# A change to a kernel

A Trainium2 kernel in raw Bass. Each change is traced through the code before it is run; then its result is given, and at the end why.

## The inputs

From the reference program:

~~~python
D_MODEL = 1024
BATCH = 1
SEQ = 256
DEPTH = 2
CTX_LEN = 256
GRID_W = 64
N_HEADS = 8
HEAD_DIM = 64
ATT_W = N_HEADS * HEAD_DIM
WIN_ROWS = 8
WIN_COLS = 16
HY_W = 512
HY_ORDER = 2
HY_SHORT = 3
HY_EMB = 33
HY_BANDS = (HY_EMB - 1) // 2
HY_FILT = 64
HY_DECAY_TARGET = 1e-2
HY_FAST_PCT = 0.3
HY_SLOW_PCT = 1.5
HY_MAX_DECAY = math.log(HY_DECAY_TARGET) / HY_FAST_PCT
HY_MIN_DECAY = math.log(HY_DECAY_TARGET) / HY_SLOW_PCT
HY_DECAY_SHIFT = 0.05
PROJ_W = 3 * ATT_W + 3 * HY_W + 2 * D_MODEL
D_FF = 2816
N_EXPERTS = 8
TOP_K = 2
N_DENSE = (DEPTH + 1) // 2
N_MOE = DEPTH // 2
N_MOD = 6
EPS = 1e-6
kernel_name = "hybrid_na_hyena_moe_dit_block"
_drawn_inputs = setup_inputs
def setup_inputs(seed: int = 0) -> dict:
    key = jax.random.key(seed)
    ks = jax.random.split(key, 32)
    f32 = jnp.float32
    def nrm(k, shape, s):
        return s * jax.random.normal(k, shape, f32)
    D = D_MODEL
    return {
        'x': nrm(ks[0], (BATCH, SEQ, D), 1.0),
        'c': nrm(ks[1], (BATCH, D), 1.0),
        'ctx': nrm(ks[2], (BATCH, CTX_LEN, D), 1.0),
        'c_ctx': nrm(ks[3], (D,), 1.0),
        'w_mod': nrm(ks[4], (DEPTH, D, N_MOD * D), 0.5 * D ** -0.5),
        'b_mod': nrm(ks[5], (DEPTH, N_MOD * D), 0.02),
        'norm1_g': 1.0 + nrm(ks[6], (DEPTH, D), 0.02),
        'norm2_g': 1.0 + nrm(ks[7], (DEPTH, D), 0.02),
        'w_in': nrm(ks[8], (DEPTH, D, PROJ_W), D ** -0.5),
        'rpb': nrm(ks[9], (DEPTH, N_HEADS, 2 * WIN_ROWS - 1, 2 * WIN_COLS - 1), 0.1),
        'hy_conv_w': nrm(ks[10], (DEPTH, HY_SHORT, 3 * HY_W), HY_SHORT ** -0.5),
        'hy_conv_b': nrm(ks[11], (DEPTH, 3 * HY_W), 0.02),
        'hy_w1': nrm(ks[12], (DEPTH, HY_EMB, HY_FILT), HY_EMB ** -0.5),
        'hy_b1': nrm(ks[13], (DEPTH, HY_FILT), 0.1),
        'hy_w2': nrm(ks[14], (DEPTH, HY_FILT, HY_FILT), HY_FILT ** -0.5),
        'hy_b2': nrm(ks[15], (DEPTH, HY_FILT), 0.1),
        'hy_w3': nrm(ks[16], (DEPTH, HY_FILT, HY_ORDER * HY_W), 0.05 * HY_FILT ** -0.5),
        'hy_freq': 1.0 + nrm(ks[17], (DEPTH, 2, HY_FILT), 0.02),
        'hy_bias': nrm(ks[18], (DEPTH, HY_ORDER, HY_W), 0.5),
        'w_pa': nrm(ks[19], (DEPTH, ATT_W, D), ATT_W ** -0.5),
        'w_pb': nrm(ks[20], (DEPTH, HY_W, D), HY_W ** -0.5),
        'w_o': nrm(ks[21], (DEPTH, D, D), D ** -0.5),
        'ffn_w1': nrm(ks[22], (N_DENSE, D, D_FF), D ** -0.5),
        'ffn_w3': nrm(ks[23], (N_DENSE, D, D_FF), D ** -0.5),
        'ffn_w2': nrm(ks[24], (N_DENSE, D_FF, D), D_FF ** -0.5),
        'moe_router': nrm(ks[25], (N_MOE, D, N_EXPERTS), D ** -0.5),
        'moe_w1': nrm(ks[26], (N_MOE, N_EXPERTS, D, D_FF), D ** -0.5),
        'moe_w3': nrm(ks[27], (N_MOE, N_EXPERTS, D, D_FF), D ** -0.5),
        'moe_w2': nrm(ks[28], (N_MOE, N_EXPERTS, D_FF, D), D_FF ** -0.5),
        'final_g': 1.0 + nrm(ks[29], (D,), 0.02),
    }
def setup_inputs(seed=0):
    import zlib
    import numpy as np
    out = dict(_drawn_inputs(seed))
    spreads = {}
    factors = {'norm1_g': 6.966,
     'norm2_g': 15.917,
     'rpb': 48.185,
     'hy_conv_b': 8.0,
     'hy_b1': 3.435,
     'hy_b2': 2.899,
     'hy_freq': 8.0,
     'final_g': 8.87}
    for name, (base, spread) in spreads.items():
        noise = np.random.default_rng([zlib.crc32(name.encode()), seed]).standard_normal(out[name].shape)
        drawn = base * np.exp(spread * noise) if base else spread * noise
        out[name] = __import__('jax').numpy.asarray(drawn.astype(out[name].dtype))
    for name, factor in factors.items():
        out[name] = (out[name] * factor).astype(out[name].dtype)
    return out
~~~

## The kernel

This version passes the check below. Parts that the changes do not touch are left out, as marked.

~~~python
import math
from contextlib import ExitStack
import numpy as np
import concourse.bass as bass
from concourse import mybir
F32 = mybir.dt.float32
R32 = mybir.dt.float32r
U32 = mybir.dt.uint32
ALU = mybir.AluOpType
ACT = mybir.ActivationFunctionType
AX = mybir.AxisListType.X
P = 128
D = 1024
DK = D // P
L = 256
TOK = 2 * L
# ... lines 17 to 19 left out
HEADS, HD = 8, 64
GRID, WIN = 64, 16
# ... lines 22 to 24 left out
NE = 8
BLK = 256
# ... lines 27 to 32 left out
NEG = -1e30
# ... lines 34 to 40 stand in the diff
SMALL_AT = {name: sum(c for _, c in SMALL[:i]) for i, (name, _) in enumerate(SMALL)}
N_SMALL = sum(c for _, c in SMALL)
POS_AT, FW1_AT, FW2_AT, FB_AT, N_MLP = 0, 256, 384, 448, 452
MOD_U, U_U, QKV_U, MERGE_U, WO_U, UP_U, DOWN_U = 24, 6, 6, 16, 4, 22, 16
MRING = 4
MCH = 48
MTRIPS = MOD_U // MRING
MODB, MTB = 4, 5
# ... lines 49 to 51 left out
SHIFT1, SCALE1, GATE1, SHIFT2, SCALE2, GATE2 = range(6)
# ... lines 53 to 57 left out
CAP, GRP = 96, 32
# ... lines 59 to 65 left out
SHORT = (1, 4, 7)
LONG_FROM = len(SHORT)
GATHERS = ((0, 1), (2, 3, 4), (5, 6, 7))
GATHER_STEPS = (4, 8, 8)
# ... lines 70 to 92 left out
def build(nc, t, out):
    base, n_units = unit_bases()
    top = ExitStack()
    with top:
        def sem(name):
            return top.enter_context(nc.semaphore(name))
# ... lines 99 to 107 left out
        X = sb(top, "x_residual", [P, DK, TOK])
# ... lines 109 to 114 left out
        ident = part_of("ident")
# ... lines 116 to 122 left out
        place_key, place_at, short_from = part_of("place_key"), part_of("place_at"), part_of("short_from")
        router = part_of("moe_router", "p (k e) -> p k e", k=DK)
        ones = sb(top, "ones", [P, P])
        eps = sb(top, "eps", [P, 1])
        unused = sb(top, "unused", [P, 1])
        svec = sb(top, "svec", [P, DK, P // MRING])
        mod = sb(top, "modulation", [P, 2 * MCH, 2])
        na1 = sb(top, "norm1_scale", [P, DK, 2])
        na2 = sb(top, "norm2_scale", [P, DK, 2])
        rs = sb(top, "rms", [P, TOK])
        mrow = rs[:, 0:BLK]
        sq = sb(top, "squares", [P, 2, TOK])
        act1 = sb(top, "filter_act", [P, L + 1])
        lone = sb(top, "lone_taps", [P, 8])
        PS = top.enter_context(nc.psum_tensor("psum", [P, 8, 512], F32))
        st = ExitStack()
        raw = sb(st, "raw_units", [P, 2, 2048])
        WH = sb(st, "units_hi", [P, 2, 2048], R32)
        WL = sb(st, "units_lo", [P, 2, 2048], R32)
        m1 = ExitStack()
        mring = sb(m1, "mod_units", [P, MRING, 2048])
# ... lines 144 to 148 left out
        HL = sb(st, "h_lo", [P, DK, TOK], R32)
# ... lines 150 to 167 left out
        def mod_rows(l, i):
            return mrow if l or 2 <= i < LATE_TRIP else mrow0[:]
# ... lines 170 to 193 left out
        bias = place("att_bias", 52, [P, HEADS, 6 * GRID])
        mask = place("att_mask", 64, [P, 6 * GRID])
        S = place("scores", 75, [P, 2, TOK])
# ... lines 197 to 203 left out
        MH = place("merged_hi", 51, [P, DK, TOK], R32)
        ML = place("merged_lo", 67, [P, DK, TOK], R32)
        part = place("hyena_part", 28, [P, DK, TOK])
# ... lines 207 to 214 left out
        def at(name, kb, shape, dt=F32):
            with ExitStack() as here:
                if kb:
                    sb(here, "gap_" + name, [P, int(kb * 256)])
                return sb(here, name, shape, dt)
        ering = [at(f"expert_units{n}", kb, [P, 2048]) for n, kb in enumerate(SLOTS_KB)]
        HTH = at("moe_h_tokens_hi", 32, [P, 2, D], R32)
        HTL = at("moe_h_tokens_lo", 40, [P, 2, D], R32)
        tri = at("before", 124, [P, P])
        iot = at("iota", 124.5, [P, ROUNDS * CAP])
        logits = at("logits", 126.5, [P, 2, NE])
# ... lines 226 to 230 left out
        msk = at("chosen", 127.0625, [P, 2, NE])
        wex = at("expert_weight", 127.125, [P, 2, NE])
        over = at("overflow", 127.1875, [P, NE])
        overi = at("overflow_flag", 127.25, [P, NE], mybir.dt.int32)
        rank = at("rank", 127.3125, [P, 2, NE])
# ... lines 236 to 242 stand in the diff
        gate_rows = at("gate2_rows", 141.5, [P, D])
        final_rows = at("final_rows", 145.5, [P, D])
# ... lines 245 to 253 left out
        key = at("place_keys", 162.0, [P, NE])
        place_of = at("places", 162.03125, [P, NE])
        order_f = at("expert_order_f", 162.0625, [P, NE])
        order_i = at("expert_order", 162.09375, [P, NE], mybir.dt.int32)
        rank_at = at("rank_by_place", 162.125, [P, 2, NE])
        late = at("rank_is_late", 162.1875, [P, 2, NE])
# ... lines 260 to 265 stand in the diff
        consts_in = sem("consts_in")
# ... lines 267 to 273 left out
        unit_done = sem("unit_done")
        evac = sem("evac")
# ... lines 276 to 282 left out
        md_pe = sem("md_pe")
        md_row, md_tr, md_out = sem("md_row"), sem("md_turn"), sem("md_out")
        setup_done = sem("setup_done")
        f_pe, f_po, f_ac, f_dv = (sem("f_" + s) for s in ("pe", "po", "ac", "dv"))
        n_sq, n_pe, n_rt = sem("n_sq"), sem("n_pe"), sem("n_rt")
        n_add = sem("n_add")
        n_t, n_hi, n_lo = sem("n_t"), sem("n_hi"), sem("n_lo")
# ... lines 290 to 302 left out
        o_ready = sem("o_ready")
# ... lines 304 to 309 stand in the diff
        p_sel = sem("p_sel")
        e_in = [sem(f"e_in{n}") for n in range(RING)]
        e_use, e_silu, e_mid, e_t = (sem("e_" + s) for s in ("use", "silu", "mid", "turned"))
        z_d, e_y = sem("z_down"), sem("e_out")
        y_gated, y_high, y_low, sc_pe, sc_ev = (sem("scatter_" + s) for s in ("gated", "hi", "lo", "pe", "ev"))
        x_pe, x_act, x_dve, gate_ready = (sem("x_" + s) for s in ("turned", "act", "dve", "gate_diag"))
        p_tr, p_selT = sem("p_tr"), sem("p_selT")
        rows_sent, row_ready, final_in = (sem("row_" + s) for s in ("sent", "index", "final"))
        row_in = [[sem(f"row_in{c_}{j_}") for j_ in range(2)] for c_ in range(2)]
        t_sq, t_sum, t_bias, t_root = (sem("t_" + s) for s in ("sq", "sum", "bias", "root"))
        g_pe, g_act, g_dve = (sem("g_" + s) for s in ("pe", "act", "dve"))
# ... lines 321 to 330 left out
        evb, n = [{}, {}], 0
# ... lines 332 to 337 left out
        att_steps = [[(qc, h) for qc in range(2 * l, 4) for h in range(HEADS)] for l in range(2)]
# ... lines 339 to 345 stand in the diff
            return sq[:, it % 2, 0:L] if q else scaled[:, k, s * L:(s + 1) * L]
# ... lines 347 to 366 left out
        def gather_steps_before(g, i):
            return sum(GATHER_STEPS) * g + sum(GATHER_STEPS[:i])
        def gather_out(i, j):
# ... lines 370 to 381 stand in the diff
            return PS[:, 0, :].rearrange("p (j t) -> p j t", j=2) if l else PS[:, 0:2, :]
# ... lines 383 to 397 left out
            def load(u, s, dst, src):
                sp.dma_start(dst, src).then_inc(raw_in[s], 16)
# ... lines 400 to 507 left out
        def _(pool):
            def load(dst, src, s):
                pool.dma_start(dst, src).then_inc(s, 16)
# ... lines 511 to 528 left out
            for l in range(2):
# ... lines 530 to 548 left out
                for k in range(1, pooled[2 * l + 1]):
                    square_add(2 * l + 1, k)
# ... lines 551 to 558 stand in the diff
                    pool.indirect_dma_start(to[:, c, :], None, expert_rows,
                                            bass.IndirectOffsetOnAxis(ap=row_i[:, 2 * c + j:2 * c + j + 1], axis=0)).then_inc(row_in[c][j], 16)
        @block.scalar
        def _(act):
            A = nc.scalar.activation
# ... lines 564 to 579 left out
            def norm_square(q, k):
                c0 = norm_c0[q]
                if 2 <= k < pooled[q] + 2:
                    act.wait_ge(n_add, adds_before[q] + max(1, k - 2))
                elif 8 * q + k >= 2:
                    act.wait_ge(n_pe, 8 * q + k - 1)
                slot = k % 2
                A(sq[:, slot, c0:TOK], X[:, k, c0:TOK], ACT.Square).then_inc(n_sq, 1)
            def root_table():
                A(unused[:], eps[:, 0:1], ACT.Sqrt)
            def norm_root(q):
                c0 = norm_c0[q]
                act.wait_ge(n_pe, 8 * q + 8)
                A(rs[:, c0:TOK], PS[:, 7, c0:TOK], ACT.Sqrt, bias=eps[:, 0:1], scale=1.0 / D).then_inc(n_rt, 1)
            def norm_hi(q, shift, hh, first=0, count=2 * DK):
                mb = MCH * (q // 2) + shift * DK
                todo = norm_items(q)
                for j in range(first, min(first + count, len(todo))):
                    k, s = todo[j]
                    it = items_before[q] + j
                    act.wait_ge(n_t, it + 1)
                    if q == 0:
                        act.wait_ge(md_out, 2)
                    dst = hh[:, k, 0:L] if q == 3 else hh[:, k, s * L:(s + 1) * L]
                    A(dst, norm_in(q, k, s, it), ACT.Identity,
                      bias=mod[:, mb + k, s:s + 1]).then_inc(n_hi, 1)
# ... lines 606 to 616 left out
            for l in range(2):
# ... lines 618 to 744 left out
                for i in range(4):
# ... lines 746 to 758 left out
                    A(MH[:, 2 * i:2 * i + 2, c0:TOK], sg[:, :, c0:TOK], ACT.Identity, scale=0.5).then_inc(m_hi, 1)
                act.wait_ge(n_lo, items_before[2 * l + 1])
                root_table()
# ... lines 762 to 772 stand in the diff
                    A(srows[:], srows[:], ACT.Silu).then_inc(rows_ready, 1)
# ... lines 774 to 783 left out
                    for m in range(DK):
                        for n in range(2):
                            u = b["down"] + 2 * m + n + 2
                            hi(u, n, u // 2, 11 * P if m < DK - 1 else 2048)
# ... lines 788 to 808 stand in the diff
                    if n:
                        act.wait_ge(e_mid, n)
                    A(sil[:, 0:rounds(g, e), 0:FF_W[r]], up_out(0, FF_W[r])[:, 0:rounds(g, e)], ACT.Silu).then_inc(e_silu, 1)
# ... lines 812 to 815 left out
                def high(e):
                    s, n = scatters_before(g, e), slots(g, e)
                    for i, (a, b) in enumerate(PIECES):
                        act.wait_ge(y_gated, 3 * s + i + 1)
# ... lines 820 to 830 stand in the diff
                        act.wait_ge(p_tr, 4 * g - 3 + q + 1 if g else 1)
                        if g:
                            A(selTs[0:CAP, 2 * q:2 * q + 2, :], PS[0:CAP, 6 + q % 2, :].rearrange("p (e t) -> p e t", e=2), ACT.Copy).then_inc(p_selT, 1)
                        else:
                            A(selT[0:CAP, 0, :], PS[0:CAP, 7, 0:L], ACT.Copy).then_inc(p_selT, 1)
                gathered(0)
# ... lines 837 to 850 stand in the diff
# ... lines 851 to 876 left out
        def _(dve):
# ... lines 878 to 907 left out
            def mod_row(l, i):
                dve.wait_ge(md_pe, MRING * trip(l, i) + MRING)
                V_.tensor_copy(mod_rows(l, i), mod_rows_out(l, i)).then_inc(md_row, 1)
            def mod_out(l, i):
                dve.wait_ge(md_tr, trip(l, i) + 1)
                m = bass.ds(MCH * l + 2 * MRING * CHUNK_AT[i], 2 * MRING)
                turned = mod_turn_out(l, i).rearrange("p (j n x) -> p n j x", j=2, n=MRING)[:, :, :, 0:2]
                TT(mod[:, m, :].rearrange("p (n j) s -> p n j s", j=2), turned,
                   bmod[:, m].rearrange("p (n j) -> p n j", j=2).unsqueeze(3).to_broadcast([P, MRING, 2, 2]),
                   ALU.add).then_inc(md_out, 1)
# ... lines 918 to 937 left out
            def norm_reciprocal(q):
                c0 = norm_c0[q]
                dve.wait_ge(n_rt, q + 1)
                link(V_.reciprocal(rs[:, c0:TOK], rs[:, c0:TOK]))
# ... lines 942 to 977 left out
            for l in range(2):
# ... lines 979 to 1166 left out
                for i in range(4):
# ... lines 1168 to 1177 left out
                    TT(sg[:, :, c0:TOK], sg[:, :, c0:TOK], part[:, 2 * i:2 * i + 2, c0:TOK], ALU.add).then_inc(m_sum, 1)
                    merge_lo(8 + 2 * i + 3)
                    dve.wait_ge(m_hi, 4 * l + i + 1)
                    STT(ML[:, 2 * i:2 * i + 2, c0:TOK], sg[:, :, c0:TOK], 0.5, MH[:, 2 * i:2 * i + 2, c0:TOK].bitcast(F32),
                        ALU.mult, ALU.subtract).then_inc(m_lo, 1)
                for n in range(WO_U):
                    dve.wait_ge(unit_done, b["wo"] + n + 1)
                    for j in range(2):
                        for s in range(l, 2):
                            m = 2 * n + j
                            cols = slice(s * L, (s + 1) * L)
                            last = STT(X[:, m, cols], PS[:, 2 * (n % 2) + j, cols], mod[:, MCH * l + GATE1 * DK + m, s:s + 1],
                                       X[:, m, cols], ALU.mult, ALU.add)
# ... lines 1191 to 1198 stand in the diff
                    mod_row(0, LATE_TRIP)
# ... lines 1200 to 1211 left out
                    for m in range(DK):
# ... lines 1213 to 1225 left out
                        if m == DK - 2:
# ... lines 1227 to 1244 stand in the diff
            for c in range(2):
                last = V_.max_index(ti[:, c, :], tv[:, c, :], logits[:, c, :])
# ... lines 1247 to 1252 left out
            TT(gt[:, :, 0:1], tv[:, :, 1:2], tv[:, :, 0:1], ALU.subtract).then_inc(r_top, 1)
            dve.wait_ge(r_mask, 1)
            link(TS(rank[:], msk[:], -1000.0, 1000.0, ALU.mult, ALU.add))
# ... lines 1256 to 1268 stand in the diff
            by_place(rank_at[:], rank[:])
            link(TT(late[:], rank_at[:], short_from.unsqueeze(1).to_broadcast([P, 2, NE]), ALU.is_ge))
# ... lines 1271 to 1301 left out
            def row_bias_of(n):
# ... lines 1303 to 1311 stand in the diff
            def experts(g):
# ... lines 1313 to 1319 stand in the diff
                    dve.wait_ge(e_use, done_at(g, e, "up3", r))
# ... lines 1321 to 1396 left out
                def added(e, h):
                    s = scatters_before(g, e)
                    for c in range(2):
# ... lines 1400 to 1402 left out
                        STT(XT[:, c, h * 512:(h + 1) * 512], PS[:, 2 * h + c, :], wex[:, c, e:e + 1], XT[:, c, h * 512:(h + 1) * 512],
                            ALU.mult, ALU.add).then_inc(sc_ev, 1)
                def rows_added():
                    for j, rows in enumerate((first_row, second_row)):
# ... lines 1407 to 1417 stand in the diff
                    dve.wait_ge(p_tr, 4 * g - 3)
                for i in range(NE // 2):
                    pair = [P, 2, 2, CAP]
                    TT(sel[:, :, 2 * i:2 * i + 2, :], iot[:, g * CAP:(g + 1) * CAP].unsqueeze(1).unsqueeze(1).to_broadcast(pair),
                       each_expert(rank_at[:, :, 2 * i:2 * i + 2], pair), ALU.is_equal).then_inc(p_sel, 1)
                    if i == 0:
                        if g == 0:
                            tokens_lo(1)
# ... lines 1426 to 1431 stand in the diff
                for e in range(NE):
                    if e:
                        turned(e - 1, 2)
# ... lines 1435 to 1444 stand in the diff
                    turned(e, 1)
# ... lines 1446 to 1467 left out
        def _(pe):
            MM, TR = nc.tensor.matmul, nc.tensor.transpose
            def mm3(o, wh, wl, xh, xl, first, last):
                MM(o, wh, xh, start=first, stop=False)
                MM(o, wh, xl, start=False, stop=False)
                return MM(o, wl, xh, start=False, stop=last)
            def ready(u):
                pe.wait_ge(lo_done, u + 1)
            def cols(s, k, j):
                a = k * BLK + j * P
                return slice(a, a + P)
            def features(s, banks, c0, xh, xl, ks=range(DK), wk=None):
                for j in range(2):
                    for n, k in enumerate(ks):
                        w = n if wk is None else wk + n
                        last = mm3(PS[:, banks + j, c0:TOK], WH[:, s, cols(s, w, j)], WL[:, s, cols(s, w, j)],
                                   xh[:, k, c0:TOK], xl[:, k, c0:TOK], n == 0, n == len(ks) - 1)
                return last
            def norm_sums(q, ks=range(DK)):
                c0 = norm_c0[q]
                for k in ks:
                    if k < pooled[q] - 1:
                        continue
                    if k == pooled[q] - 1:
                        pe.wait_ge(n_add, adds_before[q] + pooled[q] - 1)
                        MM(PS[:, 7, c0:TOK], ones[:], square_sum(q), start=True, stop=False).then_inc(n_pe, pooled[q])
# ... lines 1494 to 1504 stand in the diff
                        pe.wait_ge(m0_in[u], 16 * i)
                    else:
                        pe.wait_ge(m_in[u], 16)
                    for k in range(2 * u, 2 * u + 2):
                        for n in range(MRING):
                            a = k % 2 * D + n * BLK
                            last = MM(mod_rows_out(l, i)[n * rows:(n + 1) * rows], svec[:, k, :],
                                      mslot(l, i, u)[:, a:a + BLK], start=k == 0, stop=k == DK - 1)
                    last.then_inc(md_pe, 1)
            def mod_turn(l, i):
                pe.wait_ge(md_row, trip(l, i) + 1)
                if l or i:
                    pe.wait_ge(md_out, trip(l, i))
                for j in range(2):
                    last = TR(mod_turn_out(l, i)[:, j * P:(j + 1) * P], mod_rows(l, i)[:, j * P:(j + 1) * P], ident)
                last.then_inc(md_tr, 1)
# ... lines 1521 to 1604 left out
            for l in range(2):
# ... lines 1606 to 1783 left out
                for i in range(4):
# ... lines 1785 to 1800 left out
                        pe.wait_ge(g_part, 4 * l + 4)
# ... lines 1802 to 1807 stand in the diff
                    if n == 0:
                        for k in range(DK):
                            if k % 2 == 0:
                                pe.wait_ge(m_lo, 4 * l + 1 + k // 2)
                            for j in range(2):
# ... lines 1813 to 1823 stand in the diff
                    pe.wait_ge(evac, evb[0]["wo"] + WO_U)
                    streamed(1, 0).then_inc(unit_done, 1)
# ... lines 1826 to 1837 left out
                    for m in range(DK):
                        pe.wait_ge(evac, evb[l]["down"] + m - 1)
                        for s in range(2):
# ... lines 1841 to 1848 left out
                            last.then_inc(unit_done, 1)
                            if s == 0 and m:
                                norm_sums(2, [m - 1])
# ... lines 1852 to 1875 stand in the diff
                def gather(i):
                    first, n = GATHERS[i][0], len(GATHERS[i])
                    kp, before = DK // GATHER_STEPS[i], gather_steps_before(g, i)
                    for j in range(GATHER_STEPS[i]):
                        if i == 0 and g == 0 and j == 2:
                            pe.wait_ge(h_ev, 4)
                            pe.wait_ge(h_lo, 4)
                        if j >= 2:
                            pe.wait_ge((g_act, g_dve)[j % 2], (before + j) // 2)
                        elif before:
                            pe.wait_ge((g_act, g_dve)[j], before // 2)
# ... lines 1887 to 1899 left out
                def up(e, kind, r):
# ... lines 1901 to 1908 left out
                    for u in range(4):
                        arrived(n + u)
                        W = ering[(n + u) % RING][:, 0:8 * w].rearrange("p (k c f) -> p k c f", k=2, c=4)
# ... lines 1912 to 1919 left out
                def down(e, r):
# ... lines 1921 to 1925 left out
                    for u in range(units_of("down", r)):
# ... lines 1927 to 1929 left out
                        W = ering[(n + u) % RING][:].rearrange("p (k c f) -> p k c f", k=2, c=4)
# ... lines 1931 to 1938 left out
                def last_down():
                    e, E = NE - 1, NE * g + NE - 1
                    n = unit_at(g, e, "down", 2)
                    for rr in range(rounds(g, e)):
                        for u in range(3):
# ... lines 1944 to 1947 left out
                            W = ering[(n + u) % RING][:].rearrange("p (k c f) -> p k c f", k=2, c=4)
# ... lines 1949 to 1958 left out
                def scatter(e):
# ... lines 1960 to 1963 left out
                    for h in range(2):
# ... lines 1965 to 1968 left out
                        for i, Y, ready in ((0, YH, y_high), (1, YL, y_low)):
                            pe.wait_ge(ready, 3 * s + (1, 3)[h])
                            for c in range(2):
                                ins = MM(PS[:, 2 * h + c, :], sel_turned(g, e)[0:rows, c * P:(c + 1) * P], Y[0:rows, h * 512:(h + 1) * 512],
# ... lines 1973 to 1990 stand in the diff
                        if g == 0:
                            pe.wait_ge(p_sel, NE // 2)
                            pe.wait_ge(x_dve, 3)
                            for c in range(2):
                                ins = TR(PS[0:CAP, 7, c * P:(c + 1) * P], sel[:, c, NE - 1, :].bitcast(F32), ident)
                        else:
                            pe.wait_ge(p_sel, NE // 2 * g + q + 1)
                            if q < 2:
                                pe.wait_ge((g_act, g_dve)[q], gather_steps_before(g, 1) // 2)
                            else:
                                pe.wait_ge(p_selT, 4 * g - 3 + q - 1)
                            for j in range(2):
                                for c in range(2):
# ... lines 2004 to 2026 stand in the diff
# ... lines 2027 to 2040 left out
        self.eng, self.sem, self.n, self.i, self.per = eng, sem, 0, None, 0
# ... lines 2042 to 2046 left out
    def link(self, ins):
        ins.then_inc(self.sem, 1)
        self.n += 1
        self.eng.wait_ge(self.sem, self.n if self.i is None else self.n + self.per * self.i)
# ... lines 2051 to 2098 left out
        row, key = np.divmod(np.arange(6 * GRID), GRID)
# ... lines 2100 to 2153 left out
~~~

## The check

Each version is built for the chip and then run in the instruction-level simulator with its race detector on. The run must end, and the outputs must be finite and agree with the reference within bounds. A version can fail by a data race, a semaphore race, a deadlock, NaN or inf, wrong values, a read of memory that it has not written, or a refusal by the build. The simulator fills memory that was never written with NaN and refuses most reads of bytes that still belong to an earlier tile. The race detector takes semaphore waits and drains, with what follows from them, as order. Queue order serves between TensorE's matmuls and transposes, except in the row-tile case below; on another engine it does not order a compute instruction's write after an earlier compute instruction's read, whatever the distance. It also counts as data races, when nothing orders them, two engines on one PSUM bank and 32-partition quadrant, reads included; two matmuls from different row tiles of one tiling mode into one bank and quadrant; and two Pool instructions in which different Q7 cores both read or both write the same 16 partitions, the cores being counted from each operand's start partition. A wait on an engine's compute instruction covers its earlier compute instructions. Most reads of SBUF or PSUM bytes last written under another tensor's name are refused, padding included.

## Change 1, to the kernel above

~~~diff
--- before.py
+++ after.py
@@ -34,7 +34,7 @@
 MAGIC = 1.5 * 2.0 ** 23
 TWO_PI_PARTS = (6.28125, 0.0019350051879882812, 3.0199157663446036e-07)
 PI_CLIP = 3.1415925
-HTB = (1, 2, 3, 0)
+XTB = (4, 5, 0, 1)
 SMALL = (("cc", 2 * DK), ("ident", P), ("b_mod", 96), ("norm1_g", 2 * DK), ("norm2_g", 2 * DK),
          ("hy_conv_w", 72), ("hy_conv_b", 24), ("lone_decay", 8), ("row_base", NE), ("row_limit", NE),
          ("place_key", NE), ("place_at", NE), ("short_from", NE), ("moe_router", DK * 8))
@@ -236,7 +236,6 @@
         expert_rows = nc.dram_tensor("expert_rows", (rows_before(NE - 1), D), F32, kind="Internal").ap()
         mid = at("expert_mid", 127.5, [P, ROUNDS, BLK])
         midT = at("expert_midT", 130.5, [P, 8, CAP])
-        mo_h = at("moe_h", 133.5, [P, DK, L])
         selT = at("scatter", 30, [P, 1, L], R32)
         XT = at("x_tokens", 133.5, [P, 2, D])
         YO = at("expert_out", 104, [P, D])
@@ -260,6 +259,14 @@
         below = at("keys_below", 127.5, [P, NE, NE])
         at_place = at("expert_at_place", 127.75, [P, NE, NE])
         spread = at("by_place", 128.0, [P, 2, NE, NE])
+        router_n = at("router_scaled", 128.5, [P, DK, NE])
+        router_s = at("router_shifted", 128.75, [P, DK, NE])
+        tok_sums = at("token_square_parts", 129.0, [P, 2, 3])
+        tok_sum = at("token_square_sums", 129.0625, [P, 2])
+        tok_root = at("token_roots", 129.125, [P, 2])
+        tok_scale = at("token_scales", 129.1875, [P, 2])
+        logit_shift = at("logit_shift", 129.25, [P, NE])
+        shift_sum = at("router_shift_sum", 129.3125, [P, NE])
         sil = at("expert_silu", 149.5, [P, ROUNDS, BLK])
         G = at("gathered", 152.5, [P, DK, 3, CAP])
         sel = at("select", 24, [P, 2, NE, CAP], R32)
@@ -304,6 +311,8 @@
         r_pe, r_mask, r_rank, r_ev, h_tr, h_ev, h_lo = (sem("r_" + s) for s in
             ("pe", "mask", "rank", "ev", "htr", "hev", "hlo"))
         r_top = sem("r_top")
+        router_ready, shift_ready, tok_sq, tok_sum_ready, tok_root_ready, tok_ready = (sem("r_" + s) for s in
+            ("scaled", "shift", "sq", "sum", "root", "scale"))
         flag_ready = sem("flag_ready")
         order_ready = sem("order_ready")
         r_cnt = sem("r_cnt")
@@ -339,7 +348,7 @@
         def spectrum_bank(l, q):
             return (q + 2) % 8 if l else (0, 1, 2, 3, 6, 7)[q % 6]
         norm_c0 = [0, 0, 0, L, L, L]
-        pooled = [0, 6, 6, 6, 0, 0]
+        pooled = [0, 6, 6, 0, 0, 0]
         adds_before = [sum(c - 1 for c in pooled[:q] if c) for q in range(6)]
         items_before = [0, 16, 32, 48, 56]
         def norm_in(q, k, s, it):
@@ -370,12 +379,18 @@
             n, kp = len(GATHERS[i]), DK // GATHER_STEPS[i]
             return G[:, kp * j:kp * (j + 1), 0:n, :], \
                 PS[:, 6 + j % 2, 0:kp * n * CAP].rearrange("p (k e s) -> p k e s", k=kp, e=n)
+        def gather_evictions(i, j):
+            kp = DK // GATHER_STEPS[i]
+            to, of = gather_out(i, j)
+            for kk in range(kp):
+                k = kp * j + kk
+                yield to[:, kk], of[:, kk], na2[:, k, 1:2], mod[:, MCH + SHIFT2 * DK + k, 1:2]
         def trip(l, i):
             return MTRIPS if l else i
         def mod_rows_out(l, i):
-            return PS[:, 6 if (l, i) == (1, MTRIPS - 1) else MODB, 0:BLK]
+            return PS[:, 3 if (l, i) == (1, MTRIPS - 1) else MODB, 0:BLK]
         def mod_turn_out(l, i):
-            return PS[:, 6, BLK:2 * BLK] if (l, i) == (1, MTRIPS - 1) else PS[:, MTB, 0:BLK]
+            return PS[:, 3, BLK:2 * BLK] if (l, i) == (1, MTRIPS - 1) else PS[:, MTB, 0:BLK]
         def up_out(bank, w):
             return PS[:, bank:bank + 2, :].rearrange("p b (r f) -> p (b r) f", f=BLK)[:, 0:ROUNDS, 0:w]
         def att_gates(l):
@@ -551,8 +566,9 @@
             pool.wait_ge(unit_done, base[1]["wo"])
             load(tri[:], t["tri"], bias_in)
             load(iot[:], t["iota"], bias_in)
+            pool.wait_ge(g_pe, GATHER_STEPS[0])
+            load(final_rows[:], t["final_rows"], final_in)
             pool.wait_ge(row_ready, 1)
-            load(final_rows[:], t["final_rows"], final_in)
             pool.wait_ge(rows_sent, 16 * (NE - 1))
             for j, to in enumerate((first_row, second_row)):
                 for c in range(2):
@@ -762,11 +778,12 @@
                 for n in range(WO_U):
                     if l == 0 or n < 2:
                         hi(b["wo"] + n + 2, n % 2, b["wo"] // 2 + (n + 2) // 2)
-                    act.wait_ge(evac, evb[l]["wo"] + n + 1)
-                    for k in range(2 * n, 2 * n + 2):
-                        norm_square(2 * l + 1, k)
-                norm_root(2 * l + 1)
+                    if l == 0:
+                        act.wait_ge(evac, evb[l]["wo"] + n + 1)
+                        for k in range(2 * n, 2 * n + 2):
+                            norm_square(2 * l + 1, k)
                 if l == 0:
+                    norm_root(1)
                     norm_hi(1, SHIFT2, HH)
                     act.nop().then_inc(up_silu, 1)
                     act.wait_ge(rows_in, 16)
@@ -788,21 +805,34 @@
                         act.wait_ge(evac, evb[0]["down"] + m + 1)
                         norm_square(2, m)
                 else:
-                    act.wait_ge(unit_done, n_units)
-                    norm_hi(3, SHIFT2, mo_h)
+                    for part, pair, c, a, b_, to in ((0, 1, 0, 0, 512, 0), (0, 1, 1, 0, 512, 512), (1, 2, 0, 0, 256, 0), (1, 2, 1, 0, 256, 256), (2, 3, 0, 256, 512, 512), (2, 3, 1, 256, 512, 768)):
+                        act.wait_ge(h_tr, 2 * pair + c + 1)
+                        if part:
+                            act.wait_ge(tok_sq, part)
+                        A(sq[:, to // TOK, to % TOK:to % TOK + b_ - a], PS[:, XTB[2 * (pair // 2) + c], a:b_], ACT.Square,
+                          accum_out=tok_sums[:, c, part:part + 1]).then_inc(tok_sq, 1)
+                    act.wait_ge(tok_sum_ready, 1)
+                    A(tok_root[:], tok_sum[:], ACT.Sqrt, bias=eps[:, 0:1], scale=1.0 / D).then_inc(tok_root_ready, 1)
             def tokens_hi(hf):
                 for c in range(2):
-                    act.wait_ge(h_tr, 2 * hf + c + 1)
-                    A(HTH[:, c, hf * 512:(hf + 1) * 512], PS[:, HTB[2 * hf + c], :], ACT.Copy).then_inc(h_ev, 1)
+                    A(HTH[:, c, hf * 512:(hf + 1) * 512], PS[:, XTB[2 * hf + c], :], ACT.Identity,
+                      scale=tok_scale[:, c:c + 1]).then_inc(h_ev, 1)
+            act.wait_ge(tok_ready, 1)
             for hf in range(2):
                 tokens_hi(hf)
+            act.wait_ge(md_pe, MRING * MTRIPS + MRING)
+            A(mod_rows(1, MTRIPS - 1), mod_rows_out(1, MTRIPS - 1), ACT.Copy).then_inc(md_row, 1)
+            for c in range(2):
+                A(XT[:, c, 512:D], PS[:, XTB[2 + c], :], ACT.Copy).then_inc(x_act, 1)
             act.wait_ge(r_top, 1)
             A(gt[:, :, 1:2], gt[:, :, 0:1], ACT.Exp).then_inc(r_ev, 1)
             def experts(g):
                 def gathered(i):
                     for j in range(0, GATHER_STEPS[i], 2):
                         act.wait_ge(g_pe, gather_steps_before(g, i) + j + 1)
-                        A(*gather_out(i, j), ACT.Copy).then_inc(g_act, 1)
+                        for to, of, scale, shift in gather_evictions(i, j):
+                            last = A(to, of, ACT.Identity, bias=shift, scale=scale)
+                        last.then_inc(g_act, 1)
                 def silu(e, r):
                     n = ROUNDS * (NE * g + e) + r
                     act.wait_ge(e_use, done_at(g, e, "up1", r))
@@ -820,11 +850,8 @@
                         if s and i == 0:
                             act.wait_ge(sc_pe, 4 * s)
                         A(YH[0:n, a:b], YO[0:n, a:b], ACT.Copy).then_inc(y_high, 1)
-                def tokens_turned():
-                    for c in range(2):
-                        act.wait_ge(x_pe, 2 * c + 1)
-                        A(XT[:, c, 0:4 * P], PS[:, 6, :], ACT.Copy).then_inc(x_act, 1)
-                    act.wait_ge(x_pe, 5)
+                def gates_spread():
+                    act.wait_ge(x_pe, 1)
                     A(gate_rows[:, 0:4 * P], PS[:, 6, :], ACT.Copy).then_inc(x_act, 1)
                 def select_turned():
                     for q in range(4 if g else 1):
@@ -837,14 +864,17 @@
                 for e in range(NE):
                     silu(e, 0)
                     if e == 0:
-                        if g == 0:
-                            tokens_turned()
-                        select_turned()
+                        if g:
+                            select_turned()
                     elif g:
                         high(e - 1)
                     else:
+                        if e == 1:
+                            gates_spread()
                         rows_out(e - 1)
                     silu(e, 1)
+                    if g == 0 and e == 1:
+                        select_turned()
                     silu(e, 2)
                     if e + 1 in GATHER_AT:
                         gathered(GATHER_AT[e + 1])
@@ -1191,8 +1221,16 @@
                     last.then_inc(evac, 1)
                     if l == 0 or n < 2:
                         lo(b["wo"] + n + 2, n % 2)
-                norm_reciprocal(2 * l + 1)
+                    if l and n == 0:
+                        shift2 = mod[:, MCH + SHIFT2 * DK:MCH + (SHIFT2 + 1) * DK, 1]
+                        TT(router_n[:], router, na2[:, :, 1].unsqueeze(2).to_broadcast([P, DK, NE]), ALU.mult).then_inc(router_ready, 1)
+                        link(TT(router_s[:], router, shift2.unsqueeze(2).to_broadcast([P, DK, NE]), ALU.mult))
+                        V_.tensor_reduce(shift_sum[:], router_s[:].rearrange("p k e -> p e k"), AX, ALU.add).then_inc(router_ready, 1)
+                    if l and n == 2:
+                        dve.wait_ge(shift_ready, 1)
+                        V_.tensor_copy(logit_shift[:], PS[:, 7, 0:NE])
                 if l == 0:
+                    norm_reciprocal(1)
                     norm_lo(1, SHIFT2, na2, HH, HL)
                     for credit in (up_mid, up_lo):
                         dve.nop().then_inc(credit, 1)
@@ -1227,18 +1265,23 @@
                             rows_biased(SHIFT1, GATE1, 0, BOTH_ROWS)
                     dve.wait_ge(md_rows, 2)
                 else:
-                    norm_lo(3, SHIFT2, na2, None, None)
-                    mod_row(1, MTRIPS - 1)
+                    dve.wait_ge(tok_sq, 6)
+                    V_.tensor_reduce(tok_sum[:], tok_sums[:], AX, ALU.add).then_inc(tok_sum_ready, 1)
+                    dve.wait_ge(tok_root_ready, 1)
+                    V_.reciprocal(tok_scale[:], tok_root[:]).then_inc(tok_ready, 1)
+                    dve.wait_ge(tok_ready, 1)
             def tokens_lo(hf):
                 for c in range(2):
                     dve.wait_ge(h_ev, 2 * hf + c + 1)
-                    TT(HTL[:, c, hf * 512:(hf + 1) * 512], PS[:, HTB[2 * hf + c], :],
-                       HTH[:, c, hf * 512:(hf + 1) * 512].bitcast(F32), ALU.subtract).then_inc(h_lo, 1)
+                    STT(HTL[:, c, hf * 512:(hf + 1) * 512], PS[:, XTB[2 * hf + c], :], tok_scale[:, c:c + 1],
+                        HTH[:, c, hf * 512:(hf + 1) * 512].bitcast(F32), ALU.mult, ALU.subtract).then_inc(h_lo, 1)
             def each_expert(ap, shape):
                 return ap.unsqueeze(3).to_broadcast(shape)
             dve.wait_ge(bias_in, 16 * 6)
             dve.wait_ge(r_pe, 1)
-            link(V_.tensor_copy(logits[:], PS[:, 4:6, 0:NE]))
+            for c in range(2):
+                last = STT(logits[:, c, :], PS[:, 6, c * NE:(c + 1) * NE], tok_scale[:, c:c + 1], logit_shift[:], ALU.mult, ALU.add)
+            link(last)
             for c in range(2):
                 last = V_.max(tv[:, c, :], logits[:, c, :])
             link(last)
@@ -1256,13 +1299,12 @@
             square, twice = [P, NE, NE], [P, 2, NE, NE]
             tokens_lo(0)
             dve.wait_ge(r_cnt, 1)
-            link(STT(key[:], PS[:, 4, 0:NE], float(NE), place_key, ALU.mult, ALU.add))
+            link(STT(key[:], PS[:, 7, 0:NE], float(NE), place_key, ALU.mult, ALU.add))
             link(TT(below[:], key[:].unsqueeze(1).to_broadcast(square), key[:].unsqueeze(2).to_broadcast(square), ALU.is_lt))
             link(V_.tensor_reduce(place_of[:], below[:], AX, ALU.add))
             link(TT(at_place[:], place_of[:].unsqueeze(1).to_broadcast(square), place_at.unsqueeze(2).to_broadcast(square), ALU.is_equal))
-            mod_out(1, MTRIPS - 1)
             dve.wait_ge(r_rank, 1)
-            link(TT(rank[:], rank[:], PS[:, 5, 0:2 * NE].rearrange("p (c e) -> p c e", c=2), ALU.add))
+            link(TT(rank[:], rank[:], PS[:, 7, 2 * NE:4 * NE].rearrange("p (c e) -> p c e", c=2), ALU.add))
             def by_place(dst, src):
                 link(TT(spread[:], src.unsqueeze(2).to_broadcast(twice), at_place[:].unsqueeze(1).to_broadcast(twice), ALU.mult))
                 link(V_.tensor_reduce(dst, spread[:], AX, ALU.add))
@@ -1303,9 +1345,9 @@
                 dve.wait_ge(t_sq, n)
                 TS(row_bias[:], row_sum[:, 0, :], 1.0 / D, EPS, ALU.mult, ALU.add).then_inc(t_bias, 1)
             def overflow():
-                dve.wait_ge(r_cnt, 1)
-                link(TS(over[:], place_of[:], LONG_FROM - 0.5, float(GRP), ALU.is_lt, ALU.mult))
-                link(TT(over[:], over[:], PS[:, 4, 0:NE], ALU.add))
+                link(TS(order_f[:], place_of[:], LONG_FROM - 0.5, float(GRP), ALU.is_lt, ALU.mult))
+                link(TT(over[:], key[:], place_key, ALU.subtract))
+                link(STT(over[:], over[:], 1.0 / NE, order_f[:], ALU.mult, ALU.add))
                 link(V_.tensor_reduce(over[:, 0:1], over[:], AX, ALU.max))
                 TS(overi[:, 0:1], over[:, 0:1], CAP + 0.5, None, ALU.is_gt).then_inc(flag_ready, 1)
                 dve.wait_ge(flag_ready, 1)
@@ -1313,7 +1355,9 @@
                 def gathered(i):
                     for j in range(1, GATHER_STEPS[i], 2):
                         dve.wait_ge(g_pe, gather_steps_before(g, i) + j + 1)
-                        V_.tensor_copy(*gather_out(i, j)).then_inc(g_dve, 1)
+                        for to, of, scale, shift in gather_evictions(i, j):
+                            last = TS(to, of, scale, shift, ALU.mult, ALU.add)
+                        last.then_inc(g_dve, 1)
                 def product(e, r):
                     n = ROUNDS * (NE * g + e) + r
                     dve.wait_ge(e_silu, n + 1)
@@ -1407,11 +1451,11 @@
                         for c in range(2):
                             dve.wait_ge(row_in[c][j], 16)
                             link(STT(XT[:, c, :], rows[:, c, :], row_w[:, c, j:j + 1], XT[:, c, :], ALU.mult, ALU.add))
-                def tokens_turned():
+                def first_halves():
                     for c in range(2):
-                        dve.wait_ge(x_pe, 2 * c + 2)
-                        V_.tensor_copy(XT[:, c, 4 * P:D], PS[:, 7, :]).then_inc(x_dve, 1)
-                    dve.wait_ge(x_pe, 6)
+                        V_.tensor_copy(XT[:, c, 0:4 * P], PS[:, XTB[c], :]).then_inc(x_dve, 1)
+                def gates_spread():
+                    dve.wait_ge(x_pe, 2)
                     V_.tensor_copy(gate_rows[:, 4 * P:D], PS[:, 7, :]).then_inc(x_dve, 1)
                 if g:
                     dve.wait_ge(e_use, N_EXPERT_UNITS * g)
@@ -1426,6 +1470,7 @@
                             expert_order()
                         gathered(0)
                         if g == 0:
+                            mod_out(1, MTRIPS - 1)
                             gate_weights()
                             overflow()
                             gate_spread()
@@ -1435,10 +1480,12 @@
                     product(e, 0)
                     if e == 0:
                         if g == 0:
-                            tokens_turned()
+                            first_halves()
                     elif g:
                         parted(e - 1)
                     else:
+                        if e == 1:
+                            gates_spread()
                         gated(e - 1)
                     turned(e, 0)
                     product(e, 1)
@@ -1494,11 +1541,11 @@
                         continue
                     pe.wait_ge(n_sq, 8 * q + k + 1)
                     MM(PS[:, 7, c0:TOK], ones[:], sq[:, k % 2, c0:TOK], start=k == 0, stop=k == DK - 1).then_inc(n_pe, 1)
-            def mod_units(l, i):
+            def mod_units(l, i, first=0, end=MRING):
                 if l or i:
                     pe.wait_ge(md_row, trip(l, i))
                 rows = P // MRING
-                for u in range(MRING):
+                for u in range(first, end):
                     if l:
                         pe.wait_ge(m2_in[u], 16)
                     elif i:
@@ -1802,6 +1849,18 @@
                     if i >= 2:
                         pe.wait_ge(m_sum, 4 * l + i - 1)
                     features(1, bank + 2, c0, OAH, OAL, range(4)).then_inc(unit_done, 1)
+                def tokens_turn(pair):
+                    pe.wait_ge(evac, evb[1]["wo"] + pair + 1)
+                    for c in range(2):
+                        for m in (2 * pair, 2 * pair + 1):
+                            last = TR(PS[:, XTB[2 * (m // 4) + c], m % 4 * P:(m % 4 + 1) * P], X[:, m, L + c * P:L + (c + 1) * P], ident)
+                        last.then_inc(h_tr, 1)
+                    for m in (2 * pair, 2 * pair + 1):
+                        for c in range(2):
+                            last = MM(PS[:, 6, c * NE:(c + 1) * NE], X[:, m, L + c * P:L + (c + 1) * P], router_n[:, m, :],
+                                      start=m == 0 and c == 0, stop=m == DK - 1, skip_group_check=True)
+                    if pair == WO_U - 1:
+                        last.then_inc(r_pe, 1)
                 for n in range(WO_U):
                     ready(b["wo"] + n)
                     pe.wait_ge(evac, evb[l]["wo"] + n - 1)
@@ -1813,11 +1872,23 @@
                                 last = mm3(PS[:, j, c0:TOK], WH[:, 0, cols(0, k, j)], WL[:, 0, cols(0, k, j)],
                                            MH[:, k, c0:TOK], ML[:, k, c0:TOK], k == 0, k == DK - 1)
                     else:
-                        last = features(n % 2, 2 * (n % 2), c0, MH, ML)
+                        for j in range(2):
+                            if l and j:
+                                if n == 1:
+                                    pe.wait_ge(router_ready, 2)
+                                    MM(PS[:, 7, 0:NE], ones[:], shift_sum[:], start=True, stop=True).then_inc(shift_ready, 1)
+                                tokens_turn(n - 1)
+                            for k in range(DK):
+                                last = mm3(PS[:, 2 * (n % 2) + j, c0:TOK], WH[:, n % 2, cols(n % 2, k, j)], WL[:, n % 2, cols(n % 2, k, j)],
+                                           MH[:, k, c0:TOK], ML[:, k, c0:TOK], k == 0, k == DK - 1)
                     last.then_inc(unit_done, 1)
-                    if n:
-                        norm_sums(2 * l + 1, (2 * n - 2, 2 * n - 1))
-                norm_sums(2 * l + 1, (DK - 2, DK - 1))
+                    if n and l == 0:
+                        norm_sums(1, (2 * n - 2, 2 * n - 1))
+                if l:
+                    mod_units(1, MTRIPS - 1, 0, 1)
+                    tokens_turn(WO_U - 1)
+                else:
+                    norm_sums(1, (DK - 2, DK - 1))
                 if l == 0:
                     mod_units(0, LATE_TRIP)
                     ready(b["up"])
@@ -1852,24 +1923,13 @@
                         if m == DK - 2:
                             pe.wait_ge(md_use, BOTH_ROWS)
                             filter_taps(1)
-            mod_units(1, MTRIPS - 1)
-            pe.wait_ge(n_rt, 4)
-            for k in range(DK):
-                pe.wait_ge(n_hi, items_before[3] + k + 1)
-                for c in range(2):
-                    last = MM(PS[:, 4 + c, 0:NE], mo_h[:, k, c * P:(c + 1) * P], router[:, k, :], start=k == 0, stop=k == DK - 1)
-                if k == DK - 1:
-                    last.then_inc(r_pe, 1)
-                for c in range(2):
-                    turned = TR(PS[:, HTB[2 * (k // 4) + c], k % 4 * P:(k % 4 + 1) * P], mo_h[:, k, c * P:(c + 1) * P], ident)
-                    if k % 4 == 3:
-                        turned.then_inc(h_tr, 1)
-            mod_turn(1, MTRIPS - 1)
+            mod_units(1, MTRIPS - 1, 1, 3)
             pe.wait_ge(r_mask, 1)
-            MM(PS[:, 4, 0:NE], ones[:], msk[:, 0, :], start=True, stop=False)
-            MM(PS[:, 4, 0:NE], ones[:], msk[:, 1, :], start=False, stop=True).then_inc(r_cnt, 1)
-            MM(PS[:, 5, 0:2 * NE], tri[:], msk[:].rearrange("p c e -> p (c e)"), start=True, stop=True)
-            MM(PS[:, 5, NE:2 * NE], ones[:], msk[:, 0, :], start=False, stop=True, skip_group_check=True).then_inc(r_rank, 1)
+            MM(PS[:, 7, 0:NE], ones[:], msk[:, 0, :], start=True, stop=False)
+            MM(PS[:, 7, 0:NE], ones[:], msk[:, 1, :], start=False, stop=True).then_inc(r_cnt, 1)
+            MM(PS[:, 7, 2 * NE:4 * NE], tri[:], msk[:].rearrange("p c e -> p (c e)"), start=True, stop=True)
+            MM(PS[:, 7, 3 * NE:4 * NE], ones[:], msk[:, 0, :], start=False, stop=True, skip_group_check=True).then_inc(r_rank, 1)
+            mod_units(1, MTRIPS - 1, 3, 4)
             pe.wait_ge(h_ev, 2)
             pe.wait_ge(h_lo, 2)
             def experts(g):
@@ -1973,18 +2033,11 @@
                                          start=i == 0, stop=i == 1)
                                 if i:
                                     ins.then_inc(sc_pe, 1)
-                def tokens_turn():
-                    for q in range(4):
-                        pe.wait_ge((g_act, g_dve)[q % 2], gather_steps_before(g, 1) // 2)
-                        if q >= 2:
-                            pe.wait_ge((x_act, x_dve)[q % 2], q // 2)
-                        for kk in range(4):
-                            c = L + q // 2 * P
-                            ins = TR(PS[:, 6 + q % 2, kk * P:(kk + 1) * P], X[:, q % 2 * 4 + kk, c:c + P], ident)
-                        ins.then_inc(x_pe, 1)
+                def gates_spread():
+                    pe.wait_ge(g_act, gather_steps_before(g, 1) // 2)
+                    pe.wait_ge(g_dve, gather_steps_before(g, 1) // 2)
                     pe.wait_ge(gate_ready, 1)
                     for h in range(2):
-                        pe.wait_ge((x_act, x_dve)[h], 2)
                         MM(PS[:, 6 + h, :], ones[:], gate_diag[:, 4 * h:4 * h + 4, :].rearrange("p k f -> p (k f)"), start=True, stop=True).then_inc(x_pe, 1)
                 def select_turn():
                     for q in range(4 if g else 1):
@@ -2004,23 +2057,28 @@
                                     ins = TR(PS[0:CAP, 6 + q % 2, j * L + c * P:j * L + (c + 1) * P], sel[:, c, 2 * q + j, :].bitcast(F32), ident)
                         ins.then_inc(p_tr, 1)
                 pe.wait_ge(p_sel, NE // 2 * g + 1)
+                gather(0)
                 if g == 0:
-                    pe.wait_ge(md_out, MTRIPS + 1)
-                gather(0)
+                    mod_turn(1, MTRIPS - 1)
+                    pe.wait_ge(x_act, 2)
                 for e in range(NE):
                     up(e, "up1", 0)
+                    if g == 0 and e == 0:
+                        pe.wait_ge(md_out, MTRIPS + 1)
                     up(e, "up3", 0)
+                    if g == 0 and e == 1:
+                        gates_spread()
                     if e:
                         down(e - 1, 2)
                         if g:
                             scatter(e - 1)
                             pe.wait_ge(sc_ev, 4 * scatters_before(g, e))
-                    else:
-                        if g == 0:
-                            tokens_turn()
+                    elif g:
                         select_turn()
                     up(e, "up1", 1)
                     up(e, "up3", 1)
+                    if g == 0 and e == 1:
+                        select_turn()
                     down(e, 0)
                     up(e, "up1", 2)
                     up(e, "up3", 2)
~~~

### Trace

1. Hunks in order.
- `HTB` becomes `XTB = (4, 5, 0, 1)`.
- `mo_h` goes. Eight small tensors are placed from 128.5 to 129.34 KiB, after `spread` (128.0, 512 bytes) and over the bytes of `mid`.
- Six new semaphores.
- `pooled[3]` becomes 0. `gather_evictions` is new. The last modulation trip moves from bank 6 to bank 3.
- Pool: the `final_rows` load now follows `g_pe >= 4`.
- ScalarE: norm 3 is replaced by six accumulating Squares from PSUM and a Sqrt. `tokens_hi` reads `XTB` banks. It copies modulation rows and `XT[:, c, 512:D]`. Gathers get scale and bias. `gates_spread` and `select_turned` move to e = 1.
- VectorE: `router_n`, `router_s`, `shift_sum`, `logit_shift`, `tok_scale`; logits from bank 6; key and rank from bank 7; `mod_out` moves; `overflow` uses `key`; `first_halves`.
- TensorE: `mod_units` split; `tokens_turn(pair)` inside the `wo` loop; the count and rank matmuls move to bank 7; `mod_turn` follows `gather(0)`.

2. `tokens_turn` banks. Pairs 0 and 1 (m = 0..3) write banks 4 (c = 0) and 5 (c = 1). Pairs 2 and 3 (m = 4..7) write banks 0 and 1. `h_tr` reaches 2·pair + c + 1.
Pair 2 runs in unit n = 3, and pair 3 after it. Unit 2 used banks 0 and 1, so is it evacuated? `pe.wait_ge(evac, evb[1]["wo"] + pair + 1)` with pair = 2 asks for three evacuations, which include unit 2's. Unit 3 writes banks 2 and 3. No overlap remains.

3. ScalarE Squares against TensorE. The part 0 Squares read banks 4 and 5 after `h_tr` 3 and 4, and TensorE writes neither bank later in this phase.
The part 1 Squares have pair = 2. They wait for `h_tr >= 5` (c = 0, bank 0, columns 0:256) and `h_tr >= 6` (c = 1, bank 1).
`tokens_turn(3)` then writes m = 6, 7 into columns 256:512 of banks 0 and 1. Its only wait is `evac >= evb[1]["wo"] + 4`. The preceding `mod_units(1, MTRIPS - 1, 0, 1)` waits on `md_row` and `m2_in[0]`, both older than these Squares.
Does the `evac` increment of unit 3 come after the part 1 Squares? VectorE's path there is `unit_done`, `lo(b["wo"] + n + 2, ...)` for n < 2 only, and `shift_ready`. The `lo` calls follow ScalarE's `hi`, which stands before the Squares. `dve.wait_ge(tok_sq, 6)` comes after the last `evac`. No TensorE line waits on `tok_sq`.
In the other direction, the part 1 reads wait only up to `h_tr` 6, while pair 3's transposes give 7 and 8. So a ScalarE read and a TensorE write share bank 0, all four quadrants, with no order either way. The Trainium skill, PSUM — Partial Sum Buffer, states that a different address in the same bank and quadrant still collides. The check counts exactly this. It is a data race on every schedule.

4. The Squares among themselves. Outputs are `sq[:, 0, 0:512]` and `sq[:, 1, 0:512]` for part 0, then `sq[:, 0, 0:256]` and `sq[:, 0, 256:512]` after `tok_sq >= 1`, then `sq[:, 1, ...]` after `tok_sq >= 2`. Each overwrite follows a wait on the earlier writer. The six `tok_sums` columns are distinct, and the reduce waits for 6.

5. Bank 7 before the router. The `shift_sum` matmul in unit 1 waits for `router_ready >= 2`, which covers `router_n` and `shift_sum`. VectorE copies `logit_shift` after `shift_ready`, in iteration n = 2, before unit 3's `evac`. TensorE rewrites bank 7 only after `r_mask`. The copy has no increment of its own, but `dve.wait_ge(tok_ready, 1)` waits on a later VectorE instruction and so covers it before the logits read it.

6. Bank 6 logits. Only m = 0, c = 0 has `start`. The c = 1 columns find their bits cleared and overwrite, then accumulate. That gives both sums. VectorE reads them after `r_pe`. The gathers write bank 6 after `p_sel`, which VectorE raises later.

7. Bank 7 counts and ranks. `r_cnt` rises on the second matmul into `PS[:, 7, 0:NE]`. VectorE waits `r_cnt >= 1` and reads `PS[:, 7, 0:NE]` for `key`. TensorE goes straight on to `PS[:, 7, 2 * NE:4 * NE]` and `PS[:, 7, 3 * NE:4 * NE]` with no wait. VectorE's wait on `r_rank` stands after the `key` read. Could `tokens_lo(0)` order it? It waits on `h_ev`, which follows `tok_ready`, older than `r_mask`. Before the change these groups used banks 4 and 5. Now a VectorE read and TensorE writes share bank 7 unordered: a second data race, later than step 3.
`start=True` on the `tri` matmul clears bits and leaves the counts in columns 0:8.

8. Bank 3 modulation. Unit 0 is issued after `wo` unit 3, whose j = 1 output is bank 3, columns 256:512, with `c0` taken as L for layer 1. The modulation matmuls write columns 0:256 of bank 3 before `evac` of unit 3 is waited for. VectorE reads bank 3 after `unit_done >= b["wo"] + 4`, raised before those matmuls. So VectorE's evacuation and these TensorE writes also share bank 3 with no order between them. This third conflict lies in the same stretch as step 3 and is the same kind.

9. Deadlock check. ScalarE waits for `md_pe >= 24` before its `r_top` wait. TensorE reaches `mod_units(1, MTRIPS - 1, 3, 4)` after `r_mask`. The line that raises `r_mask` is left out; the printed VectorE order puts its wait after `r_top` and before any wait on ScalarE's Exp. `mod_turn` waits for `md_row >= 6` from the ScalarE copy, and `mod_out` follows `gathered(0)`. `x_act` gets 2 from the `XT` copies, then 3. No cycle shows in the printed lines.

10. Build. Each new VectorE instruction has at most one PSUM tensor input. The new tensors add no space beyond the existing top. The declaration of `gate_diag` is left out.

11. Weighing. Steps 3, 7 and 8 each show two engines on one PSUM bank and quadrant with no semaphore between them. Steps 3 and 8 are met first, at the end of layer 1's `wo` loop, and need no particular timing. No build refusal or hang was found ahead of them. The forecast is a data race.

Verdict before the run: it fails with a data race (chance of passing: 4 in 100).

### Result

The version failed with a data race.

~~~text
PsumBankConflict: PSUM bank conflict (core 0): DVE READ(psum) and the earlier PE WRITE(psum) both use PSUM bank 3, partitions 0-31, and nothing orders them: the earlier instruction is PE instruction #5128 and engine DVE is only synchronized with PE instructions through #5123.
Prior Instruction I-13179 :  PE Matmult out=[dt.float32@psum_set+1536:[[4096, 32], [1, 256]]] in=[dt.float32@expert_units7_set+1024:[[2048, 128], [1, 256]], dt.float32@svec_set+32:[[256, 128], [1, 32]]] start_tensor_calc=False stop_tensor_calc=False tile_size=(128, 32) tile_position=(0, 0) 
Current Instruction I-7132 : DVE TensorScalarPtr out=[dt.float32@x_residual_set+3840:[[4096, 128], [1, 256]]] in=[dt.float32@psum_set+1792:[[4096, 128], [1, 256]], dt.float32@modulation_set+143:[[192, 128], [1, 1]], dt.float32@x_residual_set+3840:[[4096, 128], [1, 256]]] op0=AluOpType.mult reverse0=False op1=AluOpType.add reverse1=False apply_transpose=False is_tensor_scalar_addr=False is_scalar_tensor_tensor=True is_tensor_tensor_scan=False negate_second_output=False  update:S[evac]++1
~~~

## Trying a fix

Step 8 found this: PE #5128 is a modulation matmul of `mod_units(1, MTRIPS - 1, 0, 1)` in bank 3, past #5123, the last that DVE's unit 3 evacuation (I-7132, inc `evac`) waited for. It must follow that `evac`, for which `tokens_turn(WO_U - 1)` waits.

~~~diff
--- before.py
+++ after.py
@@ -806,5 +806,5 @@
                         norm_square(2, m)
                 else:
-                    for part, pair, c, a, b_, to in ((0, 1, 0, 0, 512, 0), (0, 1, 1, 0, 512, 512), (1, 2, 0, 0, 256, 0), (1, 2, 1, 0, 256, 256), (2, 3, 0, 256, 512, 512), (2, 3, 1, 256, 512, 768)):
+                    for part, pair, c, a, b_, to in ((0, 1, 0, 0, 512, 0), (0, 1, 1, 0, 512, 512), (1, 3, 0, 0, 256, 0), (1, 3, 1, 0, 256, 256), (2, 3, 0, 256, 512, 512), (2, 3, 1, 256, 512, 768)):
                         act.wait_ge(h_tr, 2 * pair + c + 1)
                         if part:
@@ -823,8 +823,9 @@
             act.wait_ge(md_pe, MRING * MTRIPS + MRING)
             A(mod_rows(1, MTRIPS - 1), mod_rows_out(1, MTRIPS - 1), ACT.Copy).then_inc(md_row, 1)
-            for c in range(2):
-                A(XT[:, c, 512:D], PS[:, XTB[2 + c], :], ACT.Copy).then_inc(x_act, 1)
             act.wait_ge(r_top, 1)
             A(gt[:, :, 1:2], gt[:, :, 0:1], ACT.Exp).then_inc(r_ev, 1)
+            for c in range(2):
+                act.wait_ge(h_lo, 3 + c)
+                A(XT[:, c, 512:D], PS[:, XTB[2 + c], :], ACT.Copy).then_inc(x_act, 1)
             def experts(g):
                 def gathered(i):
@@ -1305,5 +1306,5 @@
             link(TT(at_place[:], place_of[:].unsqueeze(1).to_broadcast(square), place_at.unsqueeze(2).to_broadcast(square), ALU.is_equal))
             dve.wait_ge(r_rank, 1)
-            link(TT(rank[:], rank[:], PS[:, 7, 2 * NE:4 * NE].rearrange("p (c e) -> p c e", c=2), ALU.add))
+            link(TT(rank[:], rank[:], PS[:, 6, 2 * NE:4 * NE].rearrange("p (c e) -> p c e", c=2), ALU.add))
             def by_place(dst, src):
                 link(TT(spread[:], src.unsqueeze(2).to_broadcast(twice), at_place[:].unsqueeze(1).to_broadcast(twice), ALU.mult))
@@ -1886,6 +1887,6 @@
                         norm_sums(1, (2 * n - 2, 2 * n - 1))
                 if l:
+                    tokens_turn(WO_U - 1)
                     mod_units(1, MTRIPS - 1, 0, 1)
-                    tokens_turn(WO_U - 1)
                 else:
                     norm_sums(1, (DK - 2, DK - 1))
@@ -1928,6 +1929,6 @@
             MM(PS[:, 7, 0:NE], ones[:], msk[:, 0, :], start=True, stop=False)
             MM(PS[:, 7, 0:NE], ones[:], msk[:, 1, :], start=False, stop=True).then_inc(r_cnt, 1)
-            MM(PS[:, 7, 2 * NE:4 * NE], tri[:], msk[:].rearrange("p c e -> p (c e)"), start=True, stop=True)
-            MM(PS[:, 7, 3 * NE:4 * NE], ones[:], msk[:, 0, :], start=False, stop=True, skip_group_check=True).then_inc(r_rank, 1)
+            MM(PS[:, 6, 2 * NE:4 * NE], tri[:], msk[:].rearrange("p c e -> p (c e)"), start=True, stop=True)
+            MM(PS[:, 6, 3 * NE:4 * NE], ones[:], msk[:, 0, :], start=False, stop=True, skip_group_check=True).then_inc(r_rank, 1)
             mod_units(1, MTRIPS - 1, 3, 4)
             pe.wait_ge(h_ev, 2)
@@ -1938,4 +1939,6 @@
                     kp, before = DK // GATHER_STEPS[i], gather_steps_before(g, i)
                     for j in range(GATHER_STEPS[i]):
+                        if i == 1 and g == 0 and j == 0:
+                            pe.wait_ge(p_selT, 1)
                         if i == 0 and g == 0 and j == 2:
                             pe.wait_ge(h_ev, 4)
~~~

The swap puts bank 3 behind unit 3's `evac`. Part 1 Squares wait for pair 3 (step 3), and ranks move to bank 6, whose logits are read already (step 7). The `XT` copies wait for `h_lo`, which separates ScalarE and VectorE reads of banks 0 and 1; `gather(1)` waits for `p_selT` before rewriting banks 6 and 7. Exp goes first against a cycle. Left-out waits and byte overlaps remain the risk; passing is somewhat more likely than not. Chance of passing: 66 in 100.

The patched version passed the check.

The run confirms the patch in the simulator; it was not run on a chip. Bank 3 is cured by the swap. Part 1 Squares give up their overlap with pair 3's transposes. The bank 6, `h_lo` and `p_selT` hunks also add waits or move banks, and no run tested them alone. Running Exp first and the `p_selT` wait guard against what left-out lines may hold, so either may be unneeded.

## Why change 1 failed

The rule comes from the message and the Trainium skill, PSUM — Partial Sum Buffer, which agree: two engines on one bank and quadrant collide even at different columns.

Before the change the last trip's rows went to bank 6, which is not a `wo` output bank, and `mod_units(1, MTRIPS - 1)` was issued after the layer loop.

On a chip, an overlap would raise `PSUM_COLLISION` and likely corrupt the residual read (not run).

The trace in hindsight. Step 8 decided it and named the reported pair. Step 9 gives two wrong numbers: `MTRIPS` is 24 // 4 = 6, so ScalarE waits for `md_pe >= 28`, not 24, and `mod_turn` waits for `md_row >= 7`, not 6. Neither bears on the verdict.

Step 8 assumed `c0` = L from left-out lines; the run's message bears it out. Step 9 rested on the unprinted line that raises `r_mask`. Step 11 left steps 3 and 8 unranked; in TensorE order the modulation matmuls precede `tokens_turn(3)`, and the run stopped on them.

No message confirms steps 3 and 7 (not run separately), and the patched version has neither fault. The trace also passed over ScalarE's `XT` copies and `tokens_lo(1)`, which both read banks 0 and 1; no printed wait ordered the copies against those VectorE reads. The patched version adds one, and no run shows whether the pair would have been reported.

To carry over. When a change moves a matmul output to another PSUM bank or issues it earlier, find the ScalarE and VectorE reads and writes, before it and after it, of the same bank and 32-partition quadrants. Check that semaphore waits order each of them against the matmul, directly or through other instructions, even where the columns are disjoint.
